# A change to a kernel

A Trainium2 kernel in Tile. Each change is traced through the code before it is run; then its result is given, and at the end why.

## The inputs

From the reference program:

~~~python
D_MODEL = 1024
BATCH = 1
SEQ = 256
DEPTH = 2
GRID_W = 64
CTX_LEN = 256
N_MIXERS = 2
N_A_LAYERS = (DEPTH + 1) // 2
N_B_LAYERS = DEPTH // 2
D_FF = 2816
N_MOD = 9
EPS = 1e-6
ROPE_BASE = 10000.0
Q_BLOCK = 128
NEG_INF = -1e30
A_HEADS = 8
A_HEAD_DIM = 64
A_V_DIM = 2 * A_HEAD_DIM
A_QKV_COLS = 3 * A_HEADS * A_V_DIM
A_WIDTH = A_HEADS * A_V_DIM
B_Q_HEADS = 16
B_KV_HEADS = 4
B_HEAD_DIM = 64
B_GROUP = B_Q_HEADS // B_KV_HEADS
B_QKV_COLS = (B_Q_HEADS + 2 * B_KV_HEADS) * B_HEAD_DIM
B_WIDTH = B_Q_HEADS * B_HEAD_DIM
WINDOW = 128
BAND_BLOCK = 128
N_BRANCH = 4
A_HEADS_2 = 4
A_HEAD_DIM_2 = 128
A_WIDTH_2 = A_HEADS_2 * A_HEAD_DIM_2
IDX_HEADS = 4
IDX_DIM = 64
TOPK_MAX = 256
CB_WIDTH = 512
CB_CONV = 31
CC_WIDTH = 512
CC_CONV = 3
SB_HEADS = 4
SB_HEAD_DIM = 128
SB_WIDTH = SB_HEADS * SB_HEAD_DIM
FFN_CONV = 3
ROPE_THETA = 500000.0
ROT_FRACTION_DIV = 4
BLOCK_Q = 128
NORM_EPS = 1e-6
N_IN = sum(SPLIT_SIZES)
_drawn_inputs = setup_inputs
def setup_inputs(seed=0):
    out = dict(first_inputs(seed))
    for name, value in second_inputs(seed + 1).items():
        if name != "x":
            out[name + "_2"] = value
    return out
def setup_inputs(seed=0):
    import zlib
    import numpy as np
    out = dict(_drawn_inputs(seed))
    spreads = {}
    factors = {'b_q_gain': 6.836,
     'b_k_gain': 6.495,
     'b_sink': 8.0,
     'g_qa_2': 7.305,
     'g_ka_2': 6.951,
     'g_kidx_2': 3.006,
     'cb_conv_b_2': 2.858,
     'cb_ln_b_2': 5.791}
    for name, (base, spread) in spreads.items():
        noise = np.random.default_rng([zlib.crc32(name.encode()), seed]).standard_normal(out[name].shape)
        drawn = base * np.exp(spread * noise) if base else spread * noise
        out[name] = __import__('jax').numpy.asarray(drawn.astype(out[name].dtype))
    for name, factor in factors.items():
        out[name] = (out[name] * factor).astype(out[name].dtype)
    return out
~~~

## The kernel

This version passes the check below. Parts that the changes do not touch are left out, as marked.

~~~python
import math
from contextlib import ExitStack, contextmanager
import numpy as np
import concourse.bass as bass
import concourse.tile as tile
from concourse import mybir
from concourse._compat import with_exitstack
F32 = mybir.dt.float32
F32R = mybir.dt.float32r
I32 = mybir.dt.int32
AF = mybir.ActivationFunctionType
OP = mybir.AluOpType
AX = mybir.AxisListType
D = 1024
NC = 8
L = 256
DFF = 2816
NH = DFF // 128
EPS = 1e-6
NEG = -1e30
LAM_INIT = 0.8 - 0.6 * math.exp(-0.3 * 0)
W_IN_AQ, W_IN_AK, W_IN_AV = 0, 512, 1024
W_IN_IDX = 1536
W_IN_GA, W_IN_GB = 1860, 2372
W_IN_CB, W_IN_CC, W_IN_CX = 2884, 3396, 3908
W_IN_SQ, W_IN_SK, W_IN_SV = 4420, 4932, 5444
W_IN_GATE = 5956
ALL = [getattr(mybir.EngineType, e) for e in ("DVE", "Activation", "PE", "SP")]
# ... lines 29 to 33 left out
C_ID, C_COS, C_SIN, C_BAND, C_TRI, C_NEG, C_INV = 0, 128, 256, 384, 640, 768, 896
C_COLS = 896 + 24
# ... lines 36 to 52 left out
    t[:, C_NEG:C_NEG + 128] = -1.0
    for off, rot in ((0, 32), (16, 16)):
        h = rot // 2
        f = np.float32(500000.0) ** (-(np.arange(h, dtype=np.float32) * np.float32(2.0)) / np.float32(rot))
        t[:, C_INV + off:C_INV + off + h] = f.astype(np.float32)
    return t
class Act:
    def __init__(s, room, n, T):
        s.per = 1024 // T
        m = (n + s.per - 1) // s.per
        s.hi = [room((128, s.per, T), F32R) for _ in range(m)]
        s.lo = [room((128, s.per, T), F32R) for _ in range(m)]
    def pair(s, k, sl=slice(None)):
        i, j = divmod(k, s.per)
        return s.hi[i][:, j, sl], s.lo[i][:, j, sl]
class Net:
    def __init__(s, ctx, tc, A, out):
        s.tc, s.nc, s.A, s.out = tc, tc.nc, A, out
        s.n = 0
        pool = lambda name, bufs, **k: ctx.enter_context(tc.tile_pool(name=name, bufs=bufs, **k))
        s.cp = pool("const", 1)
        s.rp = pool("raw", 3)
        s.wp = pool("wparts", 4)
        s.hp = pool("h", 8)
        s.tp = pool("tmp", 4)
        s.sp = pool("small", 8)
        s.mp = pool("misc", 2)
        s.pp = pool("psum", 4, space=bass.MemoryType.PSUM)
        s.late = ExitStack()
        s.cls = "m"
        s.turns = True
        s.bg, s.seen, s.turn, s.every = [], [None, None], 0, 1
    @contextmanager
    def side(s, cls):
        was, s.cls = s.cls, cls
        yield
        s.cls = was
    @contextmanager
    def phase(s, big, tp=1, ts=1, tu=1, **more):
        with s.tc.tile_pool(name=s.nm("phase"), bufs=1) as s.ph:
            s.bufs = dict(big=big, tp=tp, ts=ts, tu=tu, **more)
            yield
            assert not s.bg or all(c == "m" for _, c in s.bg)
    def nm(s, p):
        s.n += 1
        return f"{p}{s.n}"
    def const(s, shape, dt=F32, name="c"):
        n = s.nm(name)
        return s.cp.tile(shape, dt, name=n, tag=n)
    def room(s, tag):
        return lambda shape, dt=F32: s.ph.tile(list(shape), dt, name=s.nm(tag), tag=tag, bufs=s.bufs[tag])
    def big(s, shape, dt=F32):
        return s.room("big")(shape, dt)
    def tmp(s, shape=(128, 512), dt=F32):
        if s.cls == "m":
            return s.tp.tile(list(shape), dt, name=s.nm("tmp"), tag="tm")
        return s.room("t" + s.cls)(shape, dt)
    def small(s, shape, dt=F32):
        return s.sp.tile(list(shape), dt, name=s.nm("sm"), tag="s" + s.cls, bufs=8)
    def ps(s, shape=(128, 512), cls=None):
        cls = cls or s.cls
        return s.pp.tile(list(shape), F32, name=s.nm("ps"), tag="p" + cls, bufs=dict(m=3, p=1, s=2, u=2)[cls])
    def hact(s, n, T):
        return Act(lambda shape, dt: s.hp.tile(list(shape), dt, name=s.nm("h"), tag="h"), n, T)
    def act(s, n, T):
        return Act(s.big, n, T)
    def beside(s, gen, cls="s"):
        s.bg.append((gen, cls))
        return gen
    @contextmanager
    def behind(s, *engines):
        left, found = set(engines), []
        for ins in reversed(s.nc.cur_bb.bb.instructions):
            if not left:
                break
            if ins.engine in left:
                left.remove(ins.engine)
                found.append(ins)
        with ExitStack() as stack:
            for ins in found:
                stack.enter_context(s.tc.issue_after(ins))
            yield
    def pinned(s, gen, *engines):
        while True:
            with s.behind(*engines):
                if next(gen, s) is s:
                    return
            yield
    def step(s, i=0):
        gen, cls = s.bg.pop(i)
        with s.side(cls):
            if next(gen, s) is not s:
                s.bg.insert(len(s.bg) if s.turns else i, (gen, cls))
    def pause(s):
        for _ in range(4):
            yield
    def pump(s):
        s.turn += 1
        for mine in (False, True):
            at = [i for i, (_, cls) in enumerate(s.bg) if (cls == "p") == mine]
            if at and not (mine and s.turn % s.every):
                s.step(at[0])
    def finish(s, gen, until=lambda: False):
        while not until():
            at = [i for i, (g, _) in enumerate(s.bg) if g is gen]
            if not at:
                return
            s.step(at[0])
    def raw(s, src):
        shape = list(src.shape)
        t = s.rp.tile(shape, F32, name=s.nm("raw"), tag="raw")
        s.nc.sync.dma_start(t, src)
        return t
    def wparts(s, view):
        shape = list(view.shape)
        hi = s.wp.tile(shape, F32R, name=s.nm("whi"), tag="whi")
        lo = s.wp.tile(shape, F32R, name=s.nm("wlo"), tag="wlo")
        s.nc.scalar.activation(hi, view, AF.Copy)
        s.nc.vector.tensor_tensor(lo, view, hi.bitcast(F32), OP.subtract)
        return hi, lo
    def mm3(s, o, a, b, first, last):
        mm = s.nc.tensor.matmul
        mm(o, a[0], b[0], start=first, stop=False)
        mm(o, a[0], b[1], start=False, stop=False)
        mm(o, a[1], b[0], start=False, stop=last)
    def split_sb(s, dst, src):
        hi, lo = dst
        s.nc.scalar.activation(hi, src, AF.Copy)
        s.nc.vector.tensor_tensor(lo, src, hi.bitcast(F32), OP.subtract)
    def weights(s, w, row0, K, col0, ncols):
        step, pstep = 2048 // K, 1024 // K
        for c0 in range(0, ncols, step):
            n = min(step, ncols - c0)
            raw = s.raw(w[row0:row0 + 128 * K, col0 + c0:col0 + c0 + n].rearrange("(k p) n -> p k n", p=128))
            for p0 in range(0, n, pstep):
                yield (c0 + p0,) + s.wparts(raw[:, :, p0:min(p0 + pstep, n)])
    def lin_t(s, w, row0, K, col0, ncols, x, T, cb):
        for c0, hi, lo in s.weights(w, row0, K, col0, ncols):
            for j in range(hi.shape[2] // 128):
                o = s.ps((128, T))
                js = slice(j * 128, (j + 1) * 128)
                for k in range(K):
                    s.mm3(o, (hi[:, k, js], lo[:, k, js]), x.pair(k), k == 0, k == K - 1)
                cb(c0 // 128 + j, o)
                s.pump()
    def lin_t_head(s, wg, gcol, wu, ucol, x, ready, on_g, on_u):
        come = (p for w, c in ((wg, gcol), (wu, ucol)) for p in s.weights(w, 0, NC, c, 256))
        parts, o = [next(come)], {}
        def run(i, st):
            if i == len(parts):
                parts.append(next(come))
            if i not in o:
                o[i] = s.ps((128, 2 * L))
            sl = slice(st * L, (st + 1) * L)
            _, hi, lo = parts[i]
            for k in range(NC):
                s.mm3(o[i][:, sl], (hi[:, k, :], lo[:, k, :]), x.pair(k, sl), k == 0, k == NC - 1)
            if not st:
                (on_u if i > 1 else on_g)(i % 2, o[i])
            s.pump()
        s.drain(ready[1])
# ... lines 214 to 217 left out
    def lin_split(s, w, row0, K, x, add, mid):
        parts = list(s.weights(w, row0, K, 0, D))
        pair = [lambda sl, a=a, k=k: a.pair(k, sl) for a, n in x for k in range(n)]
        gen = iter(())
        for st in (1, 0):
# ... lines 223 to 237 left out
    def drain(s, gen):
        for _ in gen:
            pass
    def lin_n(s, x, groups, *jobs, between=()):
        parts, outs = [], []
        for w, col0, ncols, _ in jobs:
            kk = 2048 // ncols if ncols in (256, 512) else 4
            kp = kk // 2
            views = []
            for k0 in range(0, NC, kk):
                raw = s.raw(w[128 * k0:128 * (k0 + kk), col0:col0 + ncols].rearrange("(k p) n -> p k n", p=128))
                for kq in range(0, kk, kp):
                    views.append((k0 + kq, raw[:, kq:kq + kp, :]))
            parts.append(views)
            outs.append({})
        def run(i, g, ti, k0, hi, lo):
            if g not in outs[i]:
                outs[i][g] = s.ps((128, len(groups[g]), jobs[i][2]))
            mm, o, t = s.nc.tensor.matmul, outs[i][g][:, ti, :], groups[g][ti]
            for j in range(hi.shape[1]):
                k = k0 + j
                a = x.pair(k, slice(t * 128, (t + 1) * 128))
                mm(o, a[0], hi[:, j, :], start=k == 0, stop=False)
                mm(o, a[0], lo[:, j, :], start=False, stop=False)
                mm(o, a[1], hi[:, j, :], start=False, stop=k == NC - 1)
        def done(i):
            with s.side("p"):
                jobs[i][3]([outs[i][g] for g in range(len(groups))])
            for g in groups:
                for _ in g:
                    s.pump()
        if all(len(g) == 1 for g in groups):
            for i in range(len(jobs)):
                for k0, v in parts[i]:
                    hi, lo = s.wparts(v)
                    for g in range(len(groups)):
                        run(i, g, 0, k0, hi, lo)
                done(i)
            return
        ready = [[(k0,) + s.wparts(v) for k0, v in p] for p in parts]
        for g in range(len(groups)):
            if g == 1:
                s.drain(between)
            for i in range(len(jobs)):
                for ti in range(len(groups[g])):
                    for part in ready[i]:
                        run(i, g, ti, *part)
                if g == len(groups) - 1:
                    done(i)
    def rsqrt(s, m, n):
        v = s.nc.vector
        y, a = s.small((128, n)), s.small((128, n))
        yi = y.bitcast(I32)
        v.tensor_scalar(yi, m.bitcast(I32), 1, None, op0=OP.logical_shift_right)
        v.tensor_scalar(yi, yi, -1.0, float(0x5F3759DF), op0=OP.mult, op1=OP.add)
        for _ in range(3):
            v.tensor_tensor(a, y, y, OP.mult)
            v.scalar_tensor_tensor(a, a, -0.5, m, op0=OP.mult, op1=OP.mult)
            v.scalar_tensor_tensor(y, a, 1.5, y, op0=OP.add, op1=OP.mult)
        return y
    def mean_eps(s, src, n, scale=1.0):
        m = s.small((128, n))
        s.nc.vector.tensor_scalar(m, src, scale, EPS, op0=OP.mult, op1=OP.add)
        return m
    def col_sums(s, src, w, more=None):
        o = s.ps((128, 2, 2), "s")
        for t in range(2):
            sl = slice(t * 128, (t + 1) * 128)
            s.nc.tensor.matmul(o[:, t, :], src[:, sl], w, start=True, stop=more is None)
            if more is not None:
                s.nc.tensor.matmul(o[:, t, :], more[:, sl], w, start=False, stop=True)
        return o[:, :, 0]
    def row_bcast(s, y):
        o = s.ps((128, L), "s")
        for t in range(2):
            s.nc.tensor.transpose(o[:, t * 128:(t + 1) * 128], y[:, t:t + 1].to_broadcast([128, 128]), s.ident)
        return o
    def square_sums(s, src, n, w):
        acc = s.mp.tile([128, L], F32, name=s.nm("acc"), tag="acc")
        for c in range(n - 1):
            q = acc if c == 0 else s.tmp((128, L))
            s.nc.scalar.activation(q, src(c), AF.Square)
            if c:
                s.nc.vector.tensor_tensor(acc, acc, q, OP.add)
        q = s.tmp((128, L))
        s.nc.scalar.activation(q, src(n - 1), AF.Square)
        return s.col_sums(acc, w, q)
    def watch(s, st):
        s.seen[st] = []
    def see(s, st, c):
        if s.seen[st] is None:
            return
        first = not s.seen[st]
        q = s.mp.tile([128, L], F32, name=s.nm("acc"), tag="acc") if first else s.tmp((128, L))
        s.nc.scalar.activation(q, s.X[st][:, c, :], AF.Square)
        if len(s.seen[st]) == 2:
            acc, last = s.seen[st]
            s.nc.vector.tensor_tensor(acc, acc, last, OP.add)
            s.seen[st].pop()
        s.seen[st].append(q)
    def x_rstd(s, st):
        if s.seen[st] is None:
            s.watch(st)
            for c in range(NC):
                s.see(st, c)
        sums = s.col_sums(s.seen[st][0], s.mean_d, s.seen[st][1])
        s.seen[st] = None
        return s.rsqrt(s.mean_eps(sums, 2), 2)
# ... lines 346 to 360 left out
    def norm_begun(s, *a):
        gen = s.norm_mod(*a)
        next(gen)
        return gen
    def norm_gain(s, g):
        v = s.nc.vector
        raw, h = s.hact(NC, L), s.hact(NC, L)
# ... lines 368 to 373 left out
        r = s.mp.tile([128, 2], F32, name=s.nm("rstd"), tag="rstd")
        v.tensor_copy(r, y)
        rp = s.row_bcast(y)
        rb = s.mp.tile([128, L], F32, name=s.nm("rb"), tag="rb")
        s.nc.scalar.activation(rb, rp, AF.Copy)
        def scaled():
            for c in range(NC):
                t = s.tmp((128, L))
                v.scalar_tensor_tensor(t, s.X[0][:, c, :], g[:, c:c + 1], rb, op0=OP.mult, op1=OP.mult)
                s.split_sb(h.pair(c), t)
                yield
        return raw, r, rb, h, s.beside(scaled(), "m")
    def add_gated(s, l, j):
        def add(m, o, st):
            s.mod_ready(l, j)
            x = s.X[st][:, m, :]
            s.nc.vector.scalar_tensor_tensor(x, o, s.mods[l][:, j * 8 + m, st:st + 1], x, op0=OP.mult, op1=OP.add)
            s.see(st, m)
        return add
    def by_stream(s, T, add):
        def cb(m, o):
            for st in range(T // L):
                add(m, o[:, st * L:(st + 1) * L], st)
        return cb
    def add_plain(s, m, o, scale=1.0):
        x = s.X[0][:, m, :]
        s.nc.vector.scalar_tensor_tensor(x, o, scale, x, op0=OP.mult, op1=OP.add)
        s.see(0, m)
    def ffn(s, first, h, more, T, wg, gcol, wu, ucol, wo, pre, mul, cb, tail=None):
        groups = [[0, 1]] + [list(range(a, a + 4)) for a in range(2, NH, 4)]
        last = None
        for g in groups:
            a = s.act(len(g), T)
            head = g[0] == 0
            x = first if head else h
            for c0 in range(0, len(g), 2):
                got = {}
                def on_g(j, o):
                    got[j] = pre(g[c0 + j], o, head)
                def on_u(j, o):
                    t = s.tmp((128, T))
                    mul(t, got[j], o, head)
                    s.split_sb(a.pair(c0 + j), t)
                if head and T > L:
                    s.lin_t_head(wg, gcol, wu, ucol, x, more, on_g, on_u)
                else:
                    s.lin_t(wg, 0, NC, gcol + 128 * g[c0], 256, x, T, on_g)
                    s.lin_t(wu, 0, NC, ucol + 128 * g[c0], 256, x, T, on_u)
            if head and more and T == L:
                s.finish(more)
            if last is not None:
                s.lin_t(wo, 128 * last[0][0], len(last[0]), 0, D, last[1], T, cb)
            last = g, a
        if tail is None:
            s.watch(0)
            s.lin_t(wo, 128 * last[0][0], len(last[0]), 0, D, last[1], T, cb)
        else:
            s.lin_split(wo, 128 * last[0][0], len(last[0]), [(last[1], len(last[0]))], *tail)
    def silu_t(s, c, o, head):
        t = s.tmp((128, o.shape[1]))
        s.nc.scalar.activation(t, o, AF.Silu)
        return t
    def mul_t(s, dst, g, u, head):
        s.nc.vector.tensor_tensor(dst, g, u, OP.mult)
    def ffn_mod(s, h, ready, T, l, j, wi, wo, after=None):
        add = s.add_gated(l, j + 2)
        nxt = tail = None
        if after:
            nxt = s.hact(NC, T)
            tail = add, lambda: s.norm_mod(nxt, 1, *after)
        with s.phase(big=8):
            s.ffn(h, h, ready, T, wi, 0, wi, DFF, wo, s.silu_t, s.mul_t, s.by_stream(T, add), tail)
        return nxt, after and s.norm_begun(nxt, 0, *after)
    def load_rows(s, items):
        total = sum(a.shape[0] for _, a in items)
        store = s.const((128, total), name="cols")
        at = 0
        for name, a in items:
            s.col[name] = store[:, at:at + a.shape[0]]
            at += a.shape[0]
        batches, cur, n = [], [], 0
        for name, a in items:
            r = 0
            while r < a.shape[0]:
                k = min(128 - n, a.shape[0] - r)
                cur.append((a[r:r + k], n, k))
                n += k
# ... lines 461 to 464 left out
        if n:
            batches.append((cur, n))
        at = 0
        for cur, n in batches:
            st = s.mp.tile([128, 128], F32, name=s.nm("rows"), tag="rows")
# ... lines 470 to 474 left out
            s.nc.tensor.transpose(o[:, :n], st[:n, :], s.ident[:n, :n])
            s.nc.vector.tensor_copy(store[:, at:at + n], o[:, :n])
            at += n
    def bcast_rows(s, name, ap, n, t=None):
        if t is None:
            t = s.const((128, n), name=name)
        s.nc.sync.dma_start(t, bass.AP(tensor=ap.tensor, offset=ap.offset, ap=[[0, 128], [1, n]]))
        return t
    def setup(s):
        nc, A, v = s.nc, s.A, s.nc.vector
        s.col, s.half, s.gain, s.rope = {}, {}, {}, {}
        s.K = s.const((128, C_COLS), name="K")
        nc.sync.dma_start(s.K[:, C_ID:C_COS], A["consts"][:, C_ID:C_COS])
        s.ident = s.K[:, C_ID:C_ID + 128]
        xp = s.late.enter_context(s.tc.tile_pool(name="xctx", bufs=1))
        s.X = [s.const((128, NC, L), name="X"), xp.tile([128, NC, L], F32, name="Xc")]
        s.mean_d = s.const((128, 2), name="md")
        v.memset(s.mean_d, 1.0 / D)
        s.mean_c = s.const((128, 2), name="mc")
        v.memset(s.mean_c, 1.0 / 512)
        r = lambda ap: ap.rearrange("(n p) -> n p", p=128)
        rows = s.load_rows([("c", A["c"].rearrange("o (n p) -> (o n) p", p=128)), ("c_ctx", r(A["c_ctx"]))])
        more = s.load_rows([("ada_b0", r(A["ada_b"][0])), ("subln", A["a_subln_gain"])])
        next(rows)
        next(more)
        for _ in rows:
            pass
        s.late_rows = more, s.load_rows([("ada_b1", r(A["ada_b"][1]))])
        s.csil = s.const((128, NC, 32), name="csil")
        v.memset(s.csil, 0.0)
        nc.scalar.activation(s.csil[:, :, 0], s.col["c"], AF.Silu)
        nc.scalar.activation(s.csil[:, :, 1], s.col["c_ctx"], AF.Silu)
        s.mods = [s.const((128, 72, 2), name=f"mod{l}") for l in range(2)]
        s.ada_gen, s.ada_at = [s.ada(0), s.ada(1, range(4))], [0, 0]
    def load_x(s):
        nc, A = s.nc, s.A
        for _ in range(2):
            next(s.ada_gen[0])
        tiles = []
        for st, name in ((1, "ctx"), (0, "x")):
            for t in range(2):
                raw = s.wp.tile([128, D], F32, name=s.nm("x"), tag="whi")
                nc.sync.dma_start(raw, A[name][0, 128 * t:128 * (t + 1)])
                tiles.append(raw)
        nc.sync.dma_start(s.K[:, C_COS:], A["consts"][:, C_COS:])
        for _ in s.late_rows[0]:
            pass
        for st, raw in ((1, tiles[:2]), (0, tiles[2:])):
            for c in range(0, NC, 2):
                o = s.ps((128, 2, 2, 128), "s")
                for cc in range(2):
                    for t in range(2):
                        nc.tensor.transpose(o[:, cc, t, :], raw[t][:, (c + cc) * 128:(c + cc + 1) * 128], s.ident)
                nc.vector.tensor_copy(s.X[st][:, c:c + 2, :], o.rearrange("p c t q -> p c (t q)"))
    def store_x(s):
        nc = s.nc
        ot = [s.rp.tile([128, D], F32, name=s.nm("raw"), tag="raw") for _ in range(2)]
        for c in range(0, NC, 4):
            for t in range(2):
                o = s.ps((128, 4, 128))
                for cc in range(4):
                    nc.tensor.transpose(o[:, cc, :], s.X[0][:, c + cc, t * 128:(t + 1) * 128], s.ident)
                nc.vector.tensor_copy(ot[t][:, c * 128:(c + 4) * 128], o.rearrange("p c q -> p (c q)"))
                nc.sync.dma_start(s.out[0, t * 128:(t + 1) * 128, c * 128:(c + 4) * 128],
                                  ot[t][:, c * 128:(c + 4) * 128])
    def ada(s, l, steps=range(5)):
        nc, w = s.nc, s.A["ada_w"][l]
        mod, bias = s.mods[l], s.col[f"ada_b{l}"]
        for G in steps:
            n = 2048 if G < 4 else 1024
            q = n // 4
            kk = 2048 // n
            o = s.ps((128, q))
            for k0 in range(0, NC, kk):
                raw = s.raw(w[128 * k0:128 * (k0 + kk), 2048 * G:2048 * G + n].rearrange("(k p) n -> p k n", p=128))
                for kj in range(kk):
                    k = k0 + kj
                    for j in range(4):
                        nc.tensor.matmul(o[32 * j:32 * j + 32, :], s.csil[:, k, :], raw[:, kj, j * q:(j + 1) * q],
                                         start=k == 0, stop=k == NC - 1)
                for _ in range(1 if l and G > 2 else 2 if G > 1 or l else 1):
                    yield
            t = s.tmp((128, q))
            nc.vector.tensor_copy(t, o)
            if G or l:
                yield
            nb = q // 128
            o2 = s.ps((128, nb, 128))
            for b in range(nb):
                nc.tensor.transpose(o2[:, b, :], t[:, b * 128:(b + 1) * 128], s.ident)
            nj = n // 128
            dst = mod[:, 16 * G:16 * G + nj, :].rearrange("p (j b) t -> p b j t", b=nb)
            b_ap = bias[:, 16 * G:16 * G + nj].rearrange("p (j b) -> p b j", b=nb)
            for st in range(2):
                nc.vector.tensor_tensor(dst[:, :, :, st], o2.rearrange("p b (j q) -> p b j q", q=32)[:, :, :, st],
                                        b_ap, OP.add)
            for jm in range(2 * G, min(2 * G + 2, 9)):
                mv = mod[:, 8 * jm:8 * jm + 8, :]
                if jm % 3 == 1:
                    nc.vector.tensor_scalar(mv, mv, 1.0, None, op0=OP.add)
                elif jm in (2, 8):
                    nc.vector.tensor_scalar(mv, mv, 0.5, None, op0=OP.mult)
            s.ada_at[l] = G + 1
            yield
    def mod_ready(s, l, j):
        while s.ada_at[l] <= j // 2:
            with s.side("m"):
                next(s.ada_gen[l])
    def head_tables(s):
        nc, A, v = s.nc, s.A, s.nc.vector
        cos = s.K[:, C_COS:C_COS + 128].rearrange("p (t d) -> p t d", t=2)
        sin = s.K[:, C_SIN:C_SIN + 128].rearrange("p (t d) -> p t d", t=2)
        for m in "ab":
            for x in "qk":
                key = m + x
                g = s.bcast_rows("g" + key, A[f"{m}_{x}_gain"], 64)
                if x == "q":
                    v.tensor_scalar(g, g, 64 ** -0.5, None, op0=OP.mult)
# ... lines 593 to 596 left out
                for t in range(2):
# ... lines 598 to 601 left out
                    v.tensor_tensor(d4[:, :, 1, :], s4[:, :, 1, :], g3[:, :, 0, :], OP.mult)
                s.rope[key] = (c, sn)
                s.gain[key] = g
                yield
        s.sink = s.bcast_rows("sink", A["b_sink"], 16)
        lv = s.bcast_rows("lam", A["a_lambda"], 256, s.mp.tile([128, 256], F32, name="lam", tag="rb"))
        pr = s.mp.tile([128, 2, 64], F32, name="lamp", tag="rows")
# ... lines 609 to 617 left out
    def head_norm(s, banks, nh, dh, r=None):
        v = s.nc.vector
        n = len(banks) * nh
        ss = s.small((128, n))
        for i, b in enumerate(banks):
            q = s.tmp((128, nh, dh))
            s.nc.scalar.activation(q, b, AF.Square)
            v.tensor_reduce(ss[:, i * nh:(i + 1) * nh], q, axis=AX.X, op=OP.add)
        if r is None:
            y = s.rsqrt(s.mean_eps(ss, n, 1.0 / dh), n)
        else:
            r2, m = s.small((128, len(banks))), s.small((128, n))
            v.scalar_tensor_tensor(r2, r, 1.0 / dh, r, op0=OP.mult, op1=OP.mult)
            for i in range(len(banks)):
                sl = slice(i * nh, (i + 1) * nh)
                v.tensor_scalar(m[:, sl], ss[:, sl], r2[:, i:i + 1], EPS, op0=OP.mult, op1=OP.add)
            y = s.rsqrt(m, n)
            for i in range(len(banks)):
                sl = slice(i * nh, (i + 1) * nh)
                v.tensor_scalar(y[:, sl], y[:, sl], r[:, i:i + 1], None, op0=OP.mult)
        return [y[:, i * nh:(i + 1) * nh] for i in range(len(banks))]
    def unload(s, bank):
        x = s.tmp((128, 2, 4, 64))
        s.nc.scalar.activation(x, bank.rearrange("p t (h d) -> p t h d", d=64), AF.Copy)
        return x
    def scale_heads(s, x, r):
        x = x.rearrange("p t h d -> p (t h) d")
        s.nc.vector.tensor_tensor(x, x, r[:, :, None].to_broadcast([128, 8, 64]), OP.mult)
    def rope_lat(s, x, key, out):
        v = s.nc.vector
        c, sn = s.rope[key]
        u = s.tmp((128, 2, 4, 64))
        for t in range(2):
# ... lines 651 to 657 left out
            v.tensor_tensor(out(t), u[:, t], x[:, t], OP.add)
    def gain_ctx(s, x, key, out):
        for t in range(2):
            s.nc.vector.tensor_tensor(out(t), x[:, t], s.gain[key][:, None, :].to_broadcast([128, 4, 64]), OP.mult)
    def mixer_a(s, h, ready, after):
        nc, A, v = s.nc, s.A, s.nc.vector
        w, wo = A["a_w_qkv"][0], A["a_w_o"][0]
        add = s.add_gated(0, 5)
        G = [[2, 3], [0, 1]]
        gens = []
        def done(pr):
            for gen in gens[pr][:2]:
                s.finish(gen)
            return gens[pr][2]
        def out(pr):
            oact = done(pr)
            s.lin_t(wo, 256 * pr, 2, 0, D, oact, 512, s.by_stream(512, add))
        for pr in range(4):
# ... lines 676 to 678 left out
            def qk(x):
                def cb(outs):
                    xs = [s.unload(o) for o in outs]
                    rs = s.head_norm([y.rearrange("p t h d -> p (t h) d") for y in xs], 8, 64)
                    for i, st in enumerate((1, 0)):
                        y = xs[i]
                        s.scale_heads(y, rs[i])
                        (s.gain_ctx if st else s.rope_lat)(y, "a" + x, lambda t: y[:, t])
                        o = s.ps((128, 2, 2, 128))
                        for hh in range(2):
# ... lines 689 to 693 left out
                        ov = o.rearrange("p h t q -> p h (t q)")
                        nc.scalar.activation((qt if x == "q" else kt)[:, :, sl], ov, AF.Copy)
                return cb
            def on_v(outs):
                for i, st in enumerate((1, 0)):
                    nc.scalar.activation(vt[:, 2 * st:2 * st + 2, :], outs[i], AF.Copy)
            jobs = [(w, 256 * pr, 256, qk("q")), (w, D + 256 * pr, 256, qk("k")), (w, 2 * D + 256 * pr, 256, on_v)]
            for some in (jobs[:2], jobs[2:]) if pr == 0 else [[job] for job in jobs]:
                s.lin_n(h, G, *some, between=ready)
            oact = Act(s.room("oa"), 2, 512)
            got = [[], []]
            gens.append([s.beside(s.attend_a(hh, qt, kt, vt, oact, got[hh]), "su"[hh]) for hh in range(2)] + [oact])
            if pr > 1:
                out(pr - 2)
        out(2)
        for gen, g in zip(gens[3], got):
            s.finish(gen, lambda: g)
        nxt = s.hact(NC, 512)
        def mid():
            gen = s.beside(s.norm_mod(nxt, 1, *after), "m")
            done(3)
            s.finish(gen)
            return iter(())
        s.lin_split(wo, 256 * 3, 2, [(gens[3][2], 2)], add, mid)
        return nxt, s.norm_begun(nxt, 0, *after)
    def attend_a(s, hh, qt, kt, vt, oact, got):
        nc, v = s.nc, s.nc.vector
        hi, lo = oact.pair(hh)
        for st, nk, kb in ((1, 256, L), (0, 512, 0)):
            os = s.room("o" + s.cls)((128, 2, 128))
            for qi in (2 * st, 2 * st + 1):
                mx, sm, f = s.small((128, 2)), s.small((128, 2)), s.small((128, 2))
                S = [s.ps() for _ in range(2)]
                if st:
                    pb = s.tmp((128, 2, 256))
                    P = [pb[:, c, :] for c in range(2)]
                else:
                    P = [s.tmp() for _ in range(2)]
                pt, po = S[0][:, 0:nk], S[1][:, 0:128]
                for c in range(2):
                    cs = slice(64 * c, 64 * c + 64)
                    S[c] = S[c][:, 0:nk]
                    nc.tensor.matmul(S[c], qt[cs, hh, qi * 128:(qi + 1) * 128], kt[cs, hh, kb:kb + nk],
                                     start=True, stop=True)
                for c in range(2):
                    v.tensor_reduce(mx[:, c:c + 1], S[c], axis=AX.X, op=OP.max, negate=True)
                for c in range(2):
                    nc.scalar.activation(P[c], S[c], AF.Exp, bias=mx[:, c:c + 1], accum_out=sm[:, c:c + 1])
# ... lines 742 to 745 left out
                for j in range(nk // 128):
                    nc.tensor.transpose(pt[:, j * 128:(j + 1) * 128], a[:, j * 128:(j + 1) * 128], s.ident)
                at = s.tmp((128, nk))
                nc.scalar.activation(at, pt, AF.Copy)
                for j in range(nk // 128):
                    nc.tensor.matmul(po, at[:, j * 128:(j + 1) * 128], vt[:, kb // 128 + j, hh * 128:(hh + 1) * 128],
                                     start=j == 0, stop=j == nk // 128 - 1)
                nc.scalar.activation(os[:, qi - 2 * st, :], po, AF.Copy, scale=f[:, 0:1])
# ... lines 754 to 767 left out
            yield
    def mixer_b(s, h, ready):
        nc, A, v = s.nc, s.A, s.nc.vector
        w, wo = A["b_w_qkv"][0], A["b_w_o"][0]
        G = [[2, 3], [0, 1]]
        kz = [[s.big((128, 2, 512)) for _ in range(2)] for _ in range(2)]
        for i in range(2):
            nc.gpsimd.memset(kz[0][i][64:128], 0.0)
            nc.gpsimd.memset(kz[1][i][0:64], 0.0)
        vt = s.big((128, 4, 256))
        def on_k(outs):
            xs = [s.unload(o) for o in outs]
            rs = s.head_norm([y.rearrange("p t h d -> p (t h) d") for y in xs], 8, 64)
            for i, st in enumerate((1, 0)):
                kd = [s.tmp((128, 4, 2, 64)) for _ in range(2)]
                s.scale_heads(xs[i], rs[i])
                (s.gain_ctx if st else s.rope_lat)(xs[i], "bk", lambda t: kd[t][:, :, 0, :])
                for t in range(2):
                    nc.scalar.activation(kd[t][:, :, 1, :], kd[t][:, :, 0, :], AF.Copy)
                    o = s.ps((128, 4, 128))
                    for g in range(4):
                        nc.tensor.transpose(o[:, g, :], kd[t][:, g].rearrange("p u d -> p (u d)"), s.ident)
                    sl = slice(st * L + t * 128, st * L + (t + 1) * 128)
                    for i2 in range(2):
                        nc.scalar.activation(kz[0][i2][0:64, :, sl], o[0:64, 2 * i2:2 * i2 + 2, :], AF.Copy)
                        nc.vector.tensor_copy(kz[1][i2][64:128, :, sl], o[64:128, 2 * i2:2 * i2 + 2, :])
        def on_v(outs):
            for i, st in enumerate((1, 0)):
                nc.scalar.activation(vt[:, 2 * st:2 * st + 2, :], outs[i], AF.Copy)
        s.lin_n(h, G, (w, D, 256, on_k), (w, D + 256, 256, on_v), between=ready)
        oact = s.act(8, L)
        gens = []
        for g in range(4):
            got = {}
            def on_q(outs):
                x = s.unload(outs[0])
                s.scale_heads(x, s.head_norm([x.rearrange("p t h d -> p (t h) d")], 8, 64)[0])
                s.rope_lat(x, "bq", lambda t: x[:, t])
                o = s.ps((128, 2, 2, 128))
                for cc in range(2):
                    for t in range(2):
                        nc.tensor.transpose(o[:, cc, t, :],
                                            x[:, t, 2 * cc:2 * cc + 2, :].rearrange("p h d -> p (h d)"), s.ident)
                qt = s.room("qt")((128, 2, 256))
                nc.scalar.activation(qt, o.rearrange("p c t q -> p c (t q)"), AF.Copy)
                got["q"] = qt
            for gen in gens[g - 2] if g > 1 else ():
                s.finish(gen)
            s.lin_n(h, [[0, 1]], (w, 256 * g, 256, on_q))
            gens.append([s.beside(s.attend_b(g, cc, got["q"], kz, vt, oact), "su"[cc]) for cc in range(2)])
        while s.bg:
            s.pump()
        s.watch(0)
        s.lin_t(wo, 0, NC, 0, D, oact, L, s.by_stream(L, s.add_gated(1, 5)))
    def attend_b(s, g, cc, qt, kz, vt, oact):
        nc, v = s.nc, s.nc.vector
        for hf in range(2):
            hd = 4 * g + 2 * cc + hf
            at = s.room("at")((128, 4, 256))
            banks = [s.ps() for _ in range(2)]
            for qi in range(2):
                sc = banks[qi]
                nc.tensor.matmul(sc, qt[:, cc, qi * 128:(qi + 1) * 128], kz[hf][g // 2][:, g % 2, :],
                                 start=True, stop=True)
                far = sc[:, 128 * (1 - qi):128 * (2 - qi)]
                v.tensor_tensor(far, far, s.K[:, C_BAND + 128 * qi:C_BAND + 128 * (qi + 1)], OP.add)
# ... lines 834 to 841 left out
                if hf:
                    nc.scalar.activation(p, p, AF.Copy, scale=sm[:, 1:2])
                else:
                    v.tensor_scalar(p, p, sm[:, 1:2], None, op0=OP.mult)
                for j in range(4):
                    nc.tensor.transpose(sc[:, j * 128:(j + 1) * 128], p[:, j * 128:(j + 1) * 128], s.ident)
                nc.scalar.activation(at[:, :, qi * 128:(qi + 1) * 128], sc.rearrange("p (j q) -> p j q", j=4), AF.Copy)
                yield
            hs = slice(64 * hf, 64 * hf + 64)
            po = banks[0][hs, 0:256]
            for j in range(4):
                nc.tensor.matmul(po, vt[:, j, g * 64:(g + 1) * 64], at[:, j, :], start=j == 0, stop=j == 3)
            hi, lo = oact.pair(2 * g + cc)
            s.split_sb((hi[hs], lo[hs]), po)
            yield
    def setup2(s):
        nc, A, v = s.nc, s.A, s.nc.vector
        r = lambda ap: ap.rearrange("(n p) -> n p", p=128)
        r2 = lambda ap: ap.rearrange("j (n p) -> (j n) p", p=128)
        for l in range(2):
            yield from s.load_rows([(f"{k}{l}", r(A[k + "_2"][l])) for k in
# ... lines 863 to 876 left out
    def conv_rooms(s):
        s.late.close()
        up = s.late.enter_context(s.tc.tile_pool(name="conv", bufs=1))
        s.U = up.tile([128, 4, 30 + L], F32, name="U")
        s.U2 = up.tile([128, 4, 2 + L], F32, name="U2")
        s.nc.gpsimd.memset(s.U[:, :, 0:30], 0.0)
        s.nc.gpsimd.memset(s.U2[:, :, 0:2], 0.0)
    def rope2_tables(s):
# ... lines 885 to 897 left out
        for ph in range(2):
# ... lines 899 to 914 left out
            if ph:
                v.tensor_scalar(r, r, HALF_PI_1, HALF_PI_2, op0=OP.add, op1=OP.add)
            v.tensor_scalar(r, r, 3.1415925, -3.1415925, op0=OP.min, op1=OP.max)
            nc.scalar.activation(r, r, AF.Sin)
            s.trig.append(r.rearrange("p (t n) -> p t n", t=2))
# ... lines 920 to 932 left out
    def dsa(s, l, x0, r):
        nc, v, w = s.nc, s.nc.vector, s.A["w_in_2"][l]
        G = [[0], [1]]
        got = {}
        def on_idx(outs):
            x = s.big((128, 2, 6, 64))
            wi = s.mp.tile([128, 2, 4], F32, name=s.nm("wi"), tag="wi")
# ... lines 940 to 980 left out
        def on_v(outs):
            vt = s.big((128, 2, 512))
            for t in range(2):
                nc.scalar.activation(vt[:, t, :], outs[t][:, 0, :], AF.Copy, scale=r[:, t:t + 1])
            got["v"] = vt
# ... lines 986 to 1065 left out
        def on_b(m, o):
            sg[m] = s.tmp((128, L))
            nc.scalar.activation(sg[m], o, AF.Tanh, scale=0.5)
        def on_a(m, o):
            v.scalar_tensor_tensor(s.U[:, m, 30:30 + L], sg[m], 1.0, o, op0=OP.add, op1=OP.mult)
# ... lines 1071 to 1110 left out
    def conv_c(s, l, h):
# ... lines 1112 to 1115 left out
        def on_c(m, o):
            gc[m] = s.tmp((128, L))
            nc.scalar.activation(gc[m], o, AF.Copy)
        def on_x(m, o):
            v.tensor_tensor(s.U2[:, m, 2:2 + L], o, gc[m], OP.mult)
            t = cv[m] = s.tmp((128, L))
            v.tensor_scalar(t, s.U2[:, m, 0:L], taps[:, m:m + 1], None, op0=OP.mult)
            for j in (1, 2):
                v.scalar_tensor_tensor(t, s.U2[:, m, j:j + L], taps[:, 4 * j + m:4 * j + m + 1], t,
                                       op0=OP.mult, op1=OP.add)
        def on_b(m, o):
            v.tensor_tensor(cv[m], o, cv[m], OP.mult)
            s.split_sb(oact.pair(m), cv[m])
        for half in range(2):
            for off, f in ((W_IN_CC, on_c), (W_IN_CX, on_x), (W_IN_CB, on_b)):
                s.lin_t(w, 0, NC, off + 256 * half, 256, h, L, lambda m, o: f(2 * half + m, o))
        return oact
    def stick(s, l, x0, r, h):
        nc, v, w = s.nc, s.nc.vector, s.A["w_in_2"][l]
        qs, ks = (s.hp.tile([128, 4, L], F32, name=s.nm("h"), tag="h") for _ in range(2))
        vs = s.big((128, 2, 512))
        def on_v(outs):
            for t in range(2):
                nc.scalar.activation(vs[:, t, :], outs[t][:, 0, :], AF.Copy, scale=r[:, t:t + 1])
        yield s.lin_n(x0, [[0], [1]], (w, W_IN_SV, 512, on_v))
        s.lin_t(w, 0, NC, W_IN_SQ, 512, h, L,
                lambda m, o: nc.scalar.activation(qs[:, m], o, AF.Copy, scale=128 ** -0.5))
        s.lin_t(w, 0, NC, W_IN_SK, 512, h, L, lambda m, o: nc.scalar.activation(ks[:, m], o, AF.Copy))
        got = {}
        gen = s.attend_stick(qs, ks, vs, got)
        yield s.beside(s.pinned(gen, mybir.EngineType.PE), "u"), got
    def attend_stick(s, qs, ks, vs, got):
        nc, v = s.nc, s.nc.vector
# ... lines 1149 to 1152 left out
        for hp in range(2):
            z, sp = {}, {}
            for hd in (2 * hp, 2 * hp + 1):
                o = z[hd] = s.ps((128, 384))
                mm(o[:, 0:256], ks[:, hd, 0:128], qs[:, hd, :], start=True, stop=False, skip_group_check=True)
                mm(o[:, 256:384], ks[:, hd, 128:256], qs[:, hd, 128:256], start=False, stop=False,
                   skip_group_check=True)
                sp[hd] = s.tmp((128, 384))
                nc.scalar.activation(sp[hd], o, AF.Abs)
# ... lines 1162 to 1172 left out
            for hd, o in z.items():
                p = sp[hd]
                mm(o[:, 0:256], tri, p[:, 0:256], start=False, stop=False, skip_group_check=True)
                mm(o[:, 128:256], neg, p[:, 256:384], start=False, stop=False, skip_group_check=True)
                mm(o[:, 256:384], tri, p[:, 256:384], start=False, stop=True, skip_group_check=True)
                nc.scalar.activation(p, o, AF.Exp)
                av = p.rearrange("p (b q) -> p b q", b=3)[:, 0::2, :]
                nc.gpsimd.affine_select(out=av, in_=av, **diag)
            yield from s.pause()
            for hd, o in z.items():
                a, po = sp[hd], o[:, 0:256]
                mm(po, vs[:, 0, hd * 128:(hd + 1) * 128], a[:, 0:256], start=True, stop=False, skip_group_check=True)
                mm(po[:, 128:256], vs[:, 1, hd * 128:(hd + 1) * 128], a[:, 256:384], start=False, stop=True,
                   skip_group_check=True)
                s.split_sb(oact.pair(hd), po)
            yield
    def branch(s, l, b, h, wo, gen, got, merged):
        nc, v, w = s.nc, s.nc.vector, s.A["w_in_2"][l]
        bias = s.half[f"b_gate{l}"]
        for half in range(2):
            sg = {}
            def on_g(m, o):
                sg[m] = s.tmp((128, L))
                i = 8 * b + 4 * half + m
                nc.scalar.activation(sg[m], o, AF.Tanh, scale=0.5, bias=bias[:, i:i + 1])
            def on_y(m, o):
                dst = merged[0][half][:, m, :]
                g = dst if b == 2 else sg[m]
                v.scalar_tensor_tensor(g, sg[m], 1.0, o, op0=OP.add, op1=OP.mult)
                if b == 2:
                    return
                v.tensor_tensor(dst, dst, sg[m], OP.add)
                if merged[1]:
                    s.split_sb(merged[1].pair(4 * half + m), dst)
# ... lines 1207 to 1209 left out
    def conv_pre(s, l, rb):
        nc, v = s.nc, s.nc.vector
        taps = s.col[f"ffn_conv_w{l}"]
        def pre(c, o, head):
            g = s.room("gp")((128, 2 + L))
            nc.gpsimd.memset(g[:, 0:2], 0.0)
            if head:
                v.tensor_tensor(g[:, 2:2 + L], o, rb, OP.mult)
            else:
                nc.scalar.activation(g[:, 2:2 + L], o, AF.Copy)
            t = s.tmp((128, L))
# ... lines 1221 to 1226 left out
        def mul(dst, g, u, head):
            v.tensor_tensor(dst, g, u, OP.mult)
            if head:
                v.tensor_tensor(dst, dst, rb, OP.mult)
        return pre, mul
    def layer2(s, l):
        A = s.A
        x0, r, _, h, more = s.norm_gain(s.col[f"g_mix{l}"])
        with s.phase(big=12, tp=2, ts=3, tu=3, msk=2, qi=2):
# ... lines 1236 to 1241 left out
            merged = [[s.hp.tile([128, 4, L], F32, name=s.nm("h"), tag="h") for _ in range(2)], None]
# ... lines 1243 to 1247 left out
            s.watch(0)
            s.lin_t(A["w_merge_2"][l], 0, NC, 0, D, merged[1], L, lambda m, o: s.add_plain(m, o, 0.5))
            x0, _, rb, h, more = s.norm_gain(s.col[f"g_ffn{l}"])
        with s.phase(big=8, gp=3):
            s.ffn(x0, h, more, L, A["w_ffn_gate_2"][l], 0, A["w_ffn_up_2"][l], 0, A["w_ffn_down_2"][l],
                  *s.conv_pre(l, rb), s.add_plain)
    def run(s):
        A = s.A
        s.setup()
        s.load_x()
        yield "x0"
        h = s.hact(NC, 512)
        for _ in range(3):
            next(s.ada_gen[0])
        ready = [s.norm_begun(h, st, 0, 0) for st in (0, 1)]
        s.mod_ready(0, 1)
        s.beside(s.ada_gen[0], "m")
        tables = s.beside(s.pinned(s.head_tables(), *ALL), "m")
        more = s.beside(s.pinned(s.late_rows[1], *ALL), "m")
        h, lat = s.ffn_mod(h, ready, 512, 0, 0, A["ffn_pre_wi"][0], A["ffn_pre_wo"][0], (0, 3))
        s.finish(more)
        s.finish(tables)
        s.finish(s.ada_gen[0])
        yield "pre0"
        s.beside(s.ada_gen[1], "m")
        with s.phase(big=6, tp=4, ts=3, tu=3, oa=4, os=2, ou=2):
            h, lat = s.mixer_a(h, lat, (0, 6))
        yield "mixa"
        h, lat = s.ffn_mod(h, (lat, ()), 512, 0, 6, A["ffn_post_wi"][0], A["ffn_post_wo"][0], (1, 0))
        yield "post0"
        more = s.beside(s.pinned(s.setup2(), *ALL), "m")
        h, lat = s.ffn_mod(h, (lat, ()), 512, 1, 0, A["ffn_pre_wi"][1], A["ffn_pre_wo"][1], (1, 3))
        s.finish(more)
        s.finish(s.ada_gen[1])
        yield "pre1"
        s.beside(s.ada(1, range(4, 5)), "m")
        with s.phase(big=9, tp=5, ts=2, tu=2, qt=2, at=3):
            s.mixer_b(h, lat)
        yield "mixb"
        h = s.hact(NC, L)
        s.drain(s.norm_mod(h, 0, 1, 6))
        s.ffn_mod(h, None, L, 1, 6, A["ffn_post_wi"][1], A["ffn_post_wo"][1])
        yield "post1"
        s.conv_rooms()
        s.turns = False
        s.layer2(0)
        yield "l20"
        s.layer2(1)
        yield "l21"
@with_exitstack
def tile_kernel(ctx: ExitStack, tc: tile.TileContext, A: dict, out: bass.AP):
    net = Net(ctx, tc, A, out)
    for _ in net.run():
        pass
    net.store_x()
    net.late.close()
_INS = ['x', 'c', 'ctx', 'c_ctx', 'ada_w', 'ada_b', 'ffn_pre_wi', 'ffn_pre_wo', 'ffn_post_wi', 'ffn_post_wo',
        'a_w_qkv', 'a_w_o', 'a_q_gain', 'a_k_gain', 'a_lambda', 'a_subln_gain', 'b_w_qkv', 'b_w_o', 'b_q_gain',
        'b_k_gain', 'b_sink', 'positions_2', 'g_mix_2', 'w_in_2', 'b_gate_2', 'g_qa_2', 'g_ka_2', 'g_kidx_2',
        'w_oa_2', 'cb_conv_w_2', 'cb_conv_b_2', 'cb_ln_g_2', 'cb_ln_b_2', 'w_ob_2', 'cc_conv_w_2', 'w_oc_2',
        'w_od_2', 'w_merge_2', 'g_ffn_2', 'w_ffn_gate_2', 'w_ffn_up_2', 'ffn_conv_w_2', 'w_ffn_down_2']
def kernel(**inputs):
    import concourse.bacc as _bacc
    from concourse.bass_utils import run_bass_kernel_spmd as _run
    nc = _bacc.Bacc("TRN2", target_bir_lowering=False, num_devices=1)
    arrays, A = {}, {}
    given = {name: np.ascontiguousarray(inputs[name]) for name in _INS}
    given["consts"] = shape_constants()
    for name, a in given.items():
        arrays[f"in_{name}_dram"] = a
        A[name] = nc.dram_tensor(f"in_{name}_dram", a.shape, mybir.dt.from_np(a.dtype), kind="ExternalInput").ap()
    out = nc.dram_tensor("out_0_dram", (1, L, D), F32, kind="ExternalOutput").ap()
# ... lines 1320 to 1324 left out
~~~

## The check

Each version is built for the chip and then run in the instruction-level simulator with its race detector on. The run must end, and the outputs must be finite and agree with the reference within bounds. A version can fail by a data race, a semaphore race, a deadlock, NaN or inf, wrong values, a read of memory that it has not written, or a refusal by the build. The simulator fills memory that was never written with NaN and refuses most reads of bytes that still belong to an earlier tile. Tile gives a tile its slot at its first write; tiles of one tag take their slots in the order in which the code first writes them, while other ready work may be reordered; a deadlock over slots is found when the kernel is built. The race detector takes semaphore waits and drains, with what follows from them, as order. Queue order serves between TensorE's matmuls and transposes, except in the row-tile case below; on another engine it does not order a compute instruction's write after an earlier compute instruction's read, whatever the distance. It also counts as data races, when nothing orders them, two engines on one PSUM bank and 32-partition quadrant, reads included; two matmuls from different row tiles of one tiling mode into one bank and quadrant; and two Pool instructions in which different Q7 cores both read or both write the same 16 partitions, the cores being counted from each operand's start partition. A wait on an engine's compute instruction covers its earlier compute instructions. Most reads of SBUF or PSUM bytes last written under another tensor's name are refused, padding included.

## Change 1, to the kernel above

~~~diff
--- before.py
+++ after.py
@@ -80,7 +80,7 @@
         s.pp = pool("psum", 4, space=bass.MemoryType.PSUM)
         s.late = ExitStack()
         s.cls = "m"
-        s.turns = True
+        s.turns, s.went = True, {}
         s.bg, s.seen, s.turn, s.every = [], [None, None], 0, 1
     @contextmanager
     def side(s, cls):
@@ -142,16 +142,21 @@
         gen, cls = s.bg.pop(i)
         with s.side(cls):
             if next(gen, s) is not s:
-                s.bg.insert(len(s.bg) if s.turns else i, (gen, cls))
+                s.bg.insert(i, (gen, cls))
     def pause(s):
         for _ in range(4):
             yield
     def pump(s):
         s.turn += 1
         for mine in (False, True):
-            at = [i for i, (_, cls) in enumerate(s.bg) if (cls == "p") == mine]
-            if at and not (mine and s.turn % s.every):
-                s.step(at[0])
+            first = {}
+            for i, (_, cls) in enumerate(s.bg):
+                if (cls == "p") == mine:
+                    first.setdefault(cls if s.turns else mine, i)
+            if first and not (mine and s.turn % s.every):
+                cls = min(first, key=lambda c: s.went.get(c, 0))
+                s.went[cls] = s.turn
+                s.step(first[cls])
     def finish(s, gen, until=lambda: False):
         while not until():
             at = [i for i, (g, _) in enumerate(s.bg) if g is gen]
@@ -505,7 +510,7 @@
         nc.scalar.activation(s.csil[:, :, 0], s.col["c"], AF.Silu)
         nc.scalar.activation(s.csil[:, :, 1], s.col["c_ctx"], AF.Silu)
         s.mods = [s.const((128, 72, 2), name=f"mod{l}") for l in range(2)]
-        s.ada_gen, s.ada_at = [s.ada(0), s.ada(1, range(4))], [0, 0]
+        s.ada_gen, s.ada_at = [s.ada(0), s.ada(1, range(3))], [0, 0]
     def load_x(s):
         nc, A = s.nc, s.A
         for _ in range(2):
@@ -552,7 +557,7 @@
                     for j in range(4):
                         nc.tensor.matmul(o[32 * j:32 * j + 32, :], s.csil[:, k, :], raw[:, kj, j * q:(j + 1) * q],
                                          start=k == 0, stop=k == NC - 1)
-                for _ in range(1 if l and G > 2 else 2 if G > 1 or l else 1):
+                for _ in range(2 if l and G >= 3 else 4 if l else 2 if G > 1 else 1):
                     yield
             t = s.tmp((128, q))
             nc.vector.tensor_copy(t, o)
@@ -795,6 +800,7 @@
             for i, st in enumerate((1, 0)):
                 nc.scalar.activation(vt[:, 2 * st:2 * st + 2, :], outs[i], AF.Copy)
         s.lin_n(h, G, (w, D, 256, on_k), (w, D + 256, 256, on_v), between=ready)
+        s.beside(s.ada(1, range(3, 5)), "m")
         oact = s.act(8, L)
         gens = []
         for g in range(4):
@@ -1280,7 +1286,6 @@
         s.finish(more)
         s.finish(s.ada_gen[1])
         yield "pre1"
-        s.beside(s.ada(1, range(4, 5)), "m")
         with s.phase(big=9, tp=5, ts=2, tu=2, qt=2, at=3):
             s.mixer_b(h, lat)
         yield "mixb"
~~~

### Trace

1. The hunks in order.
 - `s.went = {}`: host bookkeeping, no memory touched.
 - `step`: a stepped generator returns to index `i` instead of rotating to the tail while `s.turns` is true.
 - `pump`: groups `s.bg` by class when `turns`, takes the class least recently stepped, then that class's first entry. dropped
 - `setup`: `ada(1, range(4))` becomes `range(3)`.
 - `ada`: the yields after each raw load change for layer 1: G<3 from 2 to 4, G=3 from 1 to 2, G=4 from 1 to 2. Layer 0 keeps 2 for G>1, else 1.
 - `mixer_b`: adds `s.beside(s.ada(1, range(3, 5)), "m")` after the K/V `lin_n`.
 - `run`: drops `s.beside(s.ada(1, range(4, 5)), "m")`.

2. Is every column of `mods[1]` written before it is read? Step G writes columns 16G to 16G+15, that is j = 2G and 2G+1. Readers by j: `after=(1, 0)` needs j 0,1 (G 0); `add_gated(1, 2)` needs G 1; `(1, 3)` needs j 3,4 (G 1, 2); mixer_b's `add_gated(1, 5)` needs G 2; `norm_mod(h, 0, 1, 6)` needs j 6,7 (G 3); the last gate j 8 needs G 4. `s.finish(s.ada_gen[1])` before `yield "pre1"` leaves `ada_at[1]` = 3, so `mod_ready(1, 5)` does not step.

3. Could `mod_ready(1, 7)` call `next` on the exhausted `ada_gen[1]` and raise StopIteration? It would if `ada_at[1]` were still 3. The new generator sits in `s.bg`, and mixer_b runs `while s.bg: s.pump()` before returning. Each pump with a non-empty list steps at least one entry, so G 3 and G 4 both finish and `s.ada_at[l] = G + 1` ends at 5. Then 5 <= 3 and 5 <= 4 are false. No column is read early, and Tile orders the DVE writes before the reads by the tile's access history.

4. Contents of the moved steps. G=3: n=2048, q=512, kk=1, eight raws from column 6144; G=4: n=1024, q=256, kk=2, four raws from column 8192 to 9216 = 9·1024. `jm` for G=3 is 6,7 (7 gets +1), for G=4 is 8 (×0.5). Identical to what `range(4)` plus `range(4, 5)` did. `bias` is read from `s.col["ada_b1"]` at first `next`; that entry was set by `late_rows[1]`, finished at `pre0`. The extra yields add no instruction.

5. PSUM in mixer_b: does `ada` holding one "pm" bank through 16 yields starve `lin_n`? "pm" has 3 slots. The K/V `lin_n` holds `outs[0][0]`, `outs[1][0]`, `outs[0][1]`, exactly 3 before `done(0)`. The old code had an `ada` entry in `bg` there; the new one is added only after that call. In the `on_q` calls, `groups=[[0, 1]]`, one job: one "pm" bank for `outs`, one for `ada`'s `o`, one for `o2` at most. `on_q` itself runs under `side("p")`, and attends use "ps"/"pu". Three at most, so the slots suffice.

6. SBUF slots there: `ada`'s `t` takes "tm" (4 slots), and the raws in one step are loaded and read by matmuls in that same step. `lin_n` needs one raw of 8×256 and two `whi`/`wlo` pairs. Nothing is held across against a later need.

7. `pump` by hand in mixer_a with bg = [ada m, s0, u0]. turn 1: all `went` are 0, `min` takes the first key "m"; turn 2: "s"; turn 3: "u"; turn 4: "m" again. After s1, u1 arrive, `setdefault` keeps s0 as first of "s" until it ends. So generators of one class now run one after another, where the old code interleaved s0 and s1 over the 2 banks of "ps" and the 3 of "ts". Pressure on those tags falls.

8. Could a later pair write `oact` too soon? "oa" has 4 slots, 2 per pair, so pair 2 reuses pair 0's slots. `out(pr - 2)` first finishes pair 0, then its `lin_t` reads the act while pumping 8 times. Under FIFO pair 2 starts only when pair 1 of its class has ended. With round robin it could start at once. The number of yields in `attend_a` is left out, so whether it starts inside those 8 pumps is not decided; an early first write would only wait for the slot while the `lin_t` chain, on "pm" and "raw", needs nothing from it.

9. The same question for `qt` (2) and `at` (3): `finish(gen)` for `gens[g - 2]` precedes `lin_n` for g, so `qt` g finds a free slot. FIFO leaves at most one "s" and one "u" generator mid-way, two `at` tiles against three slots.

10. Class "m" in `pre0`: bg = [ada(0), tables, rows]. Formerly they rotated; now `ada(0)` runs first (10+18+18+10 = 56 steps), then tables, then rows, and the `finish` calls complete whatever remains. `mod_ready(0, j)` only advances the same generator further. Tables are first read in mixer_a, after `s.finish(tables)`.

11. Does layer 1's slower `ada` clash in `post0` or `pre1`? Per G: 8·4+2 = 34 steps, 102 in all, against 18 before. mixer_a gives it at least a third of some 88 pumps, `post0` some 104 more alone, so G 0 is done by the `(1, 0)` norm; if G 2 lingers into `pre1`, `mod_ready` or `finish` ends it. Its `o` then stands in "pm" during `lin_t_head` and `lin_split`, both partly left out. In `pre0` the same code already runs with `ada(0)`'s `o` live: `s.pump()` after the first run opens G 1. One foreign bank is therefore already accommodated by `lin_t_head`; for `lin_split` the printed lines do not settle the bank count.

12. `turns = False` in layer2: the key is `mine` alone, `first` holds the first index of that kind, and `step` reinserts at `i`. This equals the old `at[0]` behaviour exactly, `every` included.

13. Weighing. No new operand, engine or tile appears; dependencies stay tracked by Tile, so, row-tile pairs in one bank apart, a race here would need a new untracked access, and none was found. The riskiest point is `mod_ready(1, 7)` on the shortened generator, closed by `while s.bg: s.pump()`. The residual risk is a slot deadlock from `ada` holding a "pm" bank longer beside the partly unseen `lin_split`. The forecast is a pass.

Verdict before the run: it passes the check (chance of passing: 84 in 100).

### Result

The version passed the check.

## Why change 1 passed

A near version deadlocked:

~~~text
DeadlockException: Deadlock detected!
Tile whi2292_13950 (needed by I-13952, InstActivation from kernel.py::170) is waiting for a slot of tag 'whi' of pool 'wparts' (bufs=4); all of that tag's slots are held by whi2274_13816, whi2278_13848, whi2283_13882, whi2287_13915.
Tile raw2338_14213 (needed by I-14214, InstDMACopy from kernel.py::164) is waiting for a slot of tag 'raw' of pool 'raw' (bufs=3); all of that tag's slots are held by raw2291_13948, raw2300_14016, raw2329_14149.
Tile ps2197_13415 (needed by I-13496, InstMatmult from kernel.py::831) is waiting for a slot of tag 'pu' of pool 'psum' (bufs=2); all of that tag's slots are held by ps2196_13414, ps2212_13477.
[cut]
~~~

From that version to this one:

~~~diff
--- before.py
+++ after.py
@@ -81,5 +81,5 @@
         s.late = ExitStack()
         s.cls = "m"
-        s.turns = True
+        s.turns, s.went = True, {}
         s.bg, s.seen, s.turn, s.every = [], [None, None], 0, 1
     @contextmanager
@@ -143,5 +143,5 @@
         with s.side(cls):
             if next(gen, s) is not s:
-                s.bg.insert(len(s.bg) if s.turns else i, (gen, cls))
+                s.bg.insert(i, (gen, cls))
     def pause(s):
         for _ in range(4):
@@ -150,7 +150,12 @@
         s.turn += 1
         for mine in (False, True):
-            at = [i for i, (_, cls) in enumerate(s.bg) if (cls == "p") == mine]
-            if at and not (mine and s.turn % s.every):
-                s.step(at[0])
+            first = {}
+            for i, (_, cls) in enumerate(s.bg):
+                if (cls == "p") == mine:
+                    first.setdefault(cls if s.turns else mine, i)
+            if first and not (mine and s.turn % s.every):
+                cls = min(first, key=lambda c: s.went.get(c, 0))
+                s.went[cls] = s.turn
+                s.step(first[cls])
     def finish(s, gen, until=lambda: False):
         while not until():
@@ -553,5 +558,5 @@
                         nc.tensor.matmul(o[32 * j:32 * j + 32, :], s.csil[:, k, :], raw[:, kj, j * q:(j + 1) * q],
                                          start=k == 0, stop=k == NC - 1)
-                for _ in range(1 if l and G > 2 else 2 if G > 1 or l else 1):
+                for _ in range(2 if l and G >= 3 else 4 if l else 2 if G > 1 else 1):
                     yield
             t = s.tmp((128, q))
~~~

The weak place is `attend_b`. `banks = [s.ps() for _ in range(2)]` fills a class's whole PSUM tag (`u=2`). `banks[0]` is written at the first step and kept until `po` in the third; `banks[1]` is first written at the second. Two generators of one class, each one step in, hold one bank each and both need another. That slot rule decides the case; it comes from the code and the message.

The near version already had `s.beside(s.ada(1, range(3, 5)), "m")` in `mixer_b`, but rotated every entry through `s.bg.insert(len(s.bg) if s.turns else i, (gen, cls))`. By hand (not run), the list before the last `while s.bg` is u2, ada, s2, s3, u3. u2 and u3 each take their first step, then u2 needs its second bank. The message fits: `ps2197` waits while `ps2196` and `ps2212` hold tag 'pu'; `ps2196` and `ps2197` are likely one pair and `ps2212` the next group's. The 'whi' and 'raw' waits likely follow from it.

Now `s.bg.insert(i, (gen, cls))` and `first.setdefault(cls if s.turns else mine, i)` run one generator per class to its end.

The first kernel rotated too. There the short `ada` ended within the eight K/V pumps, so from g = 1 on each lin_n's two pumps stepped s and u once each, leaving the older pair one step ahead; each bank freed in time.

On a chip. No chip run of this version is shown, and a pass in the simulator leaves that open.

The trace in hindsight. Steps 7 and 9 carried the forecast: "FIFO leaves at most one "s" and one "u" generator mid-way" is the property that prevents the deadlock. Step 9 applied it only to `at` and `qt`, and step 5 counted only "pm"; the two-bank hold on "ps" and "pu", where the near version failed on "pu", was never followed, and step 13 placed the remaining risk in `lin_split`.

Two details are false, and neither changes a conclusion. Step 7 starts `mixer_a` with all `went` at 0 and "m" first. The pumps of `pre0` and of the first K/Q/V jobs have already set `went["m"]`, so "s" goes first, then "u", then "m". Step 2 gives every G the columns 16G to 16G+15, but for G 4 `n` is 1024, so it writes only columns 64 to 71, that is j 8. Recounted, and right: 56 steps in step 10 (10+18+18+10), 34 per G and 102 in step 11, 16 yields in step 5.

Steps 8 and 11 rested on left-out lines of `attend_a`, `lin_t_head` and `lin_split`. The pass settles both doubts for the build: no slot cycle arises there.

To carry over. When background work is added to or moved within a round-robin of generators, step the list by hand and check whether two generators of one class can each hold one slot of a tag that each needs in full. A rotation may be safe only through a phase offset that one more entry removes.
